# A change to a kernel

A Trainium2 kernel in raw Bass. Each change is traced through the code before it is run; then its result is given, and at the end why.

## The inputs

From the reference program:

~~~python
D_MODEL = 1024
BATCH = 1
SEQ = 1024
DEPTH = 1
CHUNK = 64
QBLOCK = 128
EPS = 1e-6
GLA_HEADS = 4
GLA_DK = 64
GLA_DV = 128
GLA_GATE_RANK = 16
GLA_GATE_NORMALIZER = 16.0
GLA_LOG_GATE_MIN = -1.0
MLA_HEADS = 8
MLA_Q_RANK = 256
MLA_KV_RANK = 128
MLA_NOPE = 64
MLA_ROPE = 32
MLA_V = 64
ROPE_BASE = 10000.0
GLA_QK_W = GLA_HEADS * GLA_DK
GLA_V_W = GLA_HEADS * GLA_DV
D_PROJ = 2 * GLA_QK_W + 2 * GLA_V_W + GLA_GATE_RANK + MLA_Q_RANK + MLA_KV_RANK + MLA_ROPE
D_MIX = GLA_V_W + MLA_HEADS * MLA_V
D_FF = 4 * D_MODEL
kernel_name = 'hymba_gla_mla_sqrelu_chunk_causal'
_drawn_inputs = setup_inputs
def setup_inputs(seed: int = 0) -> dict:
    key = jax.random.key(seed)
    ks = jax.random.split(key, 20)
    f32 = jnp.float32
    def w(k, shape, fan_in):
        return jax.random.normal(k, shape, f32) * fan_in ** -0.5
    def gain(k, shape):
        return 1.0 + 0.05 * jax.random.normal(k, shape, f32)
    x = jax.random.normal(ks[0], (BATCH, SEQ, D_MODEL), f32)
    offset = jax.random.randint(ks[1], (BATCH, 1), 0, 64, dtype=jnp.int32) * CHUNK
    positions = (offset + jnp.arange(SEQ, dtype=jnp.int32)[None, :]).astype(jnp.int32)
    return {
        'x': x,
        'positions': positions,
        'attn_norm': gain(ks[2], (DEPTH, D_MODEL)),
        'w_in': w(ks[3], (DEPTH, D_MODEL, D_PROJ), D_MODEL),
        'w_gate_up': w(ks[4], (DEPTH, GLA_GATE_RANK, GLA_QK_W), GLA_GATE_RANK),
        'b_gate': 0.1 * jax.random.normal(ks[5], (DEPTH, GLA_QK_W), f32),
        'gla_out_norm': gain(ks[6], (DEPTH, GLA_DV)),
        'q_a_norm': gain(ks[7], (DEPTH, MLA_Q_RANK)),
        'w_uq': w(ks[8], (DEPTH, MLA_Q_RANK, MLA_HEADS * (MLA_NOPE + MLA_ROPE)), MLA_Q_RANK),
        'kv_a_norm': gain(ks[9], (DEPTH, MLA_KV_RANK)),
        'w_ukv': w(ks[10], (DEPTH, MLA_KV_RANK, MLA_HEADS * (MLA_NOPE + MLA_V)), MLA_KV_RANK),
        'q_head_norm': gain(ks[11], (DEPTH, MLA_NOPE + MLA_ROPE)),
        'k_head_norm': gain(ks[12], (DEPTH, MLA_NOPE + MLA_ROPE)),
        'w_out': w(ks[13], (DEPTH, D_MIX, D_MODEL), D_MIX),
        'mlp_norm': gain(ks[14], (DEPTH, D_MODEL)),
        'w_up': w(ks[15], (DEPTH, D_MODEL, D_FF), D_MODEL),
        'w_down': w(ks[16], (DEPTH, D_FF, D_MODEL), D_FF),
    }
def setup_inputs(seed=0):
    import zlib
    import numpy as np
    out = dict(_drawn_inputs(seed))
    spreads = {}
    factors = {'b_gate': 15.71,
     'q_a_norm': 8.0,
     'kv_a_norm': 7.91,
     'q_head_norm': 8.0,
     'k_head_norm': 8.0,
     'w_gate_up': 7.217,
     'gla_out_norm': 8.0,
     'mlp_norm': 4.596}
    for name, (base, spread) in spreads.items():
        noise = np.random.default_rng([zlib.crc32(name.encode()), seed]).standard_normal(out[name].shape)
        drawn = base * np.exp(spread * noise) if base else spread * noise
        out[name] = jnp.asarray(drawn.astype(out[name].dtype))
    for name, factor in factors.items():
        out[name] = (out[name] * factor).astype(out[name].dtype)
    return out
~~~

## The kernel

This version passes the check below. Parts that the changes do not touch are left out, as marked.

~~~python
from contextlib import ExitStack
import concourse.bass as bass
from concourse import mybir
F32 = mybir.dt.float32
F32R = mybir.dt.float32r
I32 = mybir.dt.int32
ALU = mybir.AluOpType
ACT = mybir.ActivationFunctionType
AX = mybir.AxisListType
P = 128
T, D, FF = 1024, 1024, 4096
NB = T // P
KT = D // P
W = 512
NH = D // W
EPS = 1e-6
CHUNK = 64
GH, GDK, GDV, GR = 4, 64, 128, 16
GT = GH * GDK // P
GATE_NORM, LOG_GATE_MIN = 16.0, -1.0
MH, QR, KVR, NOPE, ROPE, MV = 8, 256, 128, 64, 32, 64
DQK = NOPE + ROPE
HALF = ROPE // 2
ROPE_BASE = 10000.0
SCALE = float(DQK) ** -0.5
# ... lines 26 to 33 left out
IN_GROUPS, OUT_GROUPS = 4, NH
# ... lines 35 to 40 left out
def layer(nc, x, positions, attn_norm, w_in, w_gate_up, b_gate, gla_out_norm, q_a_norm, w_uq,
          kv_a_norm, w_ukv, q_head_norm, k_head_norm, w_out, mlp_norm, w_up, w_down, out):
    x_d = x[0].rearrange("(b p) d -> b p d", p=P)
# ... lines 44 to 49 left out
    with ctx:
# ... lines 51 to 54 left out
        KB = 1024
        def at(name, shape, offset, dt=F32):
            return nc.alloc_sbuf_tensor_at(name, shape, dt, offset=base + offset)
        A, B, X, E, RAW, GB, C = 0, 64 * KB, 128 * KB, 160 * KB, 192 * KB, 200 * KB, 204 * KB
# ... lines 59 to 61 left out
        x0 = at("x0", [P, NB, D], X)
# ... lines 63 to 66 left out
        g_cum = at("g_cum", [P, GT, T], 120 * KB)
        g_log = at("g_log", [P, GT, T], 104 * KB)
# ... lines 69 to 87 left out
        gqk = at("gqk", [P, 2, DQK], GB)
# ... lines 89 to 97 left out
        g_q, g_k, g_qs, g_ks, g_ke, g_qf = (at(f"g_{name}", [P, 2, GT, P], 168 * KB + 2 * KB * n)
                                            for n, name in enumerate(("q", "k", "qs", "ks", "ke", "qf")))
        sc = at("sc", [P, GH, P], 180 * KB)
        state = at("state", [P, 2, GT, 2 * GDV], 182 * KB)
# ... lines 102 to 107 left out
        xs = at("xs", [P, NB, D], X)
        act_hi = at("act_hi", [P, FT, T], E, F32R)
        act_lo = at("act_lo", [P, FT, T], E + 16 * KB, F32R)
        xn2 = at("xn2", [P, 2, D], E + 24 * KB)
# ... lines 112 to 130 left out
        bg = small("bg", [P, GT])
# ... lines 132 to 134 left out
        decay = small("decay", [P, GT, NB])
# ... lines 136 to 148 left out
        x_in = [sem(f"x_in{b}") for b in range(NB)]
        raw_in = [sem(f"raw_in{s}") for s in range(RING)]
        gain_in, consts_in, phase_in, mla_w_in = sem("gain_in"), sem("consts_in"), sem("phase_in"), sem("mla_w_in")
# ... lines 152 to 155 left out
        xT_ready, ahi_done, alo_done = sem("xT_ready"), sem("ahi_done"), sem("alo_done")
        z_ready, z_out = sem("z_ready"), sem("z_out")
        gqk_ready, freq_ready = sem("gqk_ready"), sem("freq_ready")
# ... lines 159 to 161 left out
        logit_ready, logit_out, softplus_ready = sem("logit_ready"), sem("logit_out"), sem("softplus_ready")
# ... lines 163 to 177 left out
        zv_in, zg_in = sem("zv_in"), sem("zg_in")
        s_ready, max_ready, p_ready, rden_ready = sem("s_ready"), sem("max_ready"), sem("p_ready"), sem("rden_ready")
        pT_ready, pT_out, pT_out2, pv_done = sem("pT_ready"), sem("pT_out"), sem("pT_out2"), sem("pv_done")
        om_ready, omT_ready = sem("om_ready"), sem("omT_ready")
        m_mix_hi, m_mix_lo = sem("m_mix_hi"), sem("m_mix_lo")
        up_ready, up_bank_free, relu_ready = sem("up_ready"), sem("up_bank_free"), sem("relu_ready")
        acthi_done, actlo_done, y_ready, y_bank_free = sem("acthi_done"), sem("actlo_done"), sem("y_ready"), sem("y_bank_free")
        block = ctx.enter_context(nc.Block())
        def raw_value(q, k):
            n = 2 * q + k // RING + 1
            return 16 * n + (16 * (k // RING + 1) if isinstance(q, int) and q == 0 else 32)
        Q_UP = IN_GROUPS + OUT_GROUPS
        OUT_ORDER = [GH + i for i in range(MH // 2 - 1)] + [0, 1, 2] + [KT - 1, 3]
# ... lines 191 to 197 stand in the diff
        ORDER = [b for n in range(NB // 2) for b in (n, NB - 1 - n)]
        STEPS = [(h, b) for h in range(MH) for b in ORDER]
        SECOND = NB // 2
        def mix_due(h, n):
            if h == MH:
                return MH // 2 - 1, n
            return (h // 2 - 1, n // 2) if h % 2 == 0 and h >= 2 and n in (1, 3) else None
        def mix_part(p, half):
            last = p == MH // 2 - 1
            return GH + p, slice(half * W, (half + 1) * W), 5 if last and half else 1
        @block.sync
        def _(sp):
            def piece(q, k, src):
                if not (isinstance(q, int) and q == 0 and k < RING):
                    sp.wait_ge(wlo_done, KT * q + k - RING + 1)
                sp.dma_start(raw[:, k % RING, 0:src.shape[-1]], src).then_inc(raw_in[k % RING], 16)
            def in_piece(q, k):
                if q == 0:
                    piece(0, k, w_in_d[k, :, C_MLA:C_MLA + MLA_W])
                    sp.dma_start(raw[:, k % RING, MLA_W:ZM],
                                 w_in_d[k, :, C_GATE:C_GATE + GR]).then_inc(raw_in[k % RING], 16)
# ... lines 219 to 224 stand in the diff
                if h >= 2:
                    sp.wait_ge(s_ready, NB * (h - 1))
                sp.dma_start(m_qT[:, h % 2, :], q_d[h]).then_inc(head_in[h % 2], 16)
                sp.dma_start(m_kT[:, h % 2, :], k_d[h]).then_inc(head_in[h % 2], 16)
            def stores(s):
                if NB <= s < 3 * NB:
                    n = s - NB
                    sp.wait_ge(z_out, s + 1)
                    sp.dma_start(z_d[n // NB, n % NB], z_stage[:, n % 2, :]).then_inc(z_stored[n % 2], 16)
                b = prep(s, HEADS)
                if b is not None:
                    sp.wait_ge(qkv_out, b + 1)
                    sp.dma_start(v_d[b], v_stage[:, :]).then_inc(v_stored, 16)
                b = prep(s, HEADS_T)
                if b is not None:
                    blk = slice(b * P, (b + 1) * P)
                    sp.wait_ge(qT_out, b + 1)
                    sp.dma_start(q_d[:, :, blk].rearrange("h d t -> d h t"), q_stage[:, :, :]).then_inc(q_stored, 16)
                    sp.wait_ge(kT_out, b + 1)
                    sp.dma_start(k_d[:, :, blk].rearrange("h d t -> d h t"), k_stage[:, :, :]).then_inc(k_stored, 16)
                if s == START[-1] + HEADS_T:
                    sp.wait_ge(q_stored, 16 * NB)
                    sp.wait_ge(k_stored, 16 * NB)
                    sp.wait_ge(v_stored, 16 * NB)
                    head(0)
                    for n in range(2):
                        half = slice(n * NB // 2, (n + 1) * NB // 2)
                        sp.dma_start(m_v[:, half, :], v_d[half].rearrange("b p n -> p b n")).then_inc(v_in[n], 16)
                    head(1)
            for q in range(IN_GROUPS):
                if q + 1 < IN_GROUPS:
                    for k in range(RING + 2):
                        in_piece(q + 1, k)
                if q == 0:
                    sp.wait_ge(alo_done, 2 * NB)
                    sp.dma_start(m_uq[:, :, :], w_uq[0].rearrange("(k p) n -> p k n", p=P)).then_inc(mla_w_in, 16)
                    sp.dma_start(m_ukv[:, :], w_ukv[0]).then_inc(mla_w_in, 16)
                for b in range(NB - 1):
                    stores(NB * q + b)
                if q + 1 < IN_GROUPS:
                    for k in range(RING + 2, KT):
                        in_piece(q + 1, k)
                else:
                    for k in range(RING):
                        piece(IN_GROUPS, k, w_out_d[0, row_tile(IN_GROUPS, k)])
                stores(NB * q + NB - 1)
            sp.wait_ge(z_ready, NB * IN_GROUPS)
            for n in range(2):
                sp.wait_ge(z_stored[n], 16 * NB)
            sp.dma_start(zv[:, :, :], z_d[0].rearrange("b p n -> p b n")).then_inc(zv_in, 16)
            sp.dma_start(zg[:, :, :], z_d[1].rearrange("b p n -> p b n")).then_inc(zg_in, 16)
            for h in range(2, MH):
                head(h)
            for k in range(RING, KT):
                piece(IN_GROUPS, k, w_out_d[0, row_tile(IN_GROUPS, k)])
            sp.wait_ge(pv_done, len(STEPS))
            for i in range(2):
                for b in range(4 * i, 4 * i + 4):
                    sp.dma_start(xs[:, b, :], x_d[b]).then_inc(x_in[b], 16)
                for k in range(RING * i, RING * i + RING):
                    piece(IN_GROUPS + 1, k, w_out_d[1, row_tile(IN_GROUPS, k)])
            def mlp_pieces(g):
                for k in range(KT):
                    piece(Q_UP + 2 * g, k, w_up_d[g, k])
                for k in range(KT):
                    piece(Q_UP + 1 + 2 * g, k, w_down_d[g, k // NH, k % NH])
            with sp.Fori(0, FG) as g:
                mlp_pieces(g)
            for b in range(NB):
                sp.wait_ge(y_bank_free, 4 + 2 * NB * (FG - 1) + 2 * b + 2)
                sp.dma_start(out_d[b], xs[:, b, :]).then_inc(stored, 16)
            sp.wait_ge(stored, 16 * NB)
        @block.gpsimd
        def _(pool):
            steps = [0]
            def step(ins):
                steps[0] += 1
                ins.then_inc(pool_step, 1)
                pool.wait_ge(pool_step, steps[0])
            def rsqrt(dst, src, n, ready):
                step(pool.tensor_scalar(dst, src, 1.0 / n, EPS, ALU.mult, ALU.add))
# ... lines 306 to 324 left out
            step(pool.memset(ident[:, :], 0.0))
            pool.affine_select(out=ident[:, :], in_=ident[:, :], compare_op=ALU.not_equal, fill=1.0, base=0,
                               pattern=[[-1, P]], channel_multiplier=1).then_inc(ident_ready, 1)
            step(pool.memset(minus_half[:, :], -0.5))
# ... lines 329 to 332 left out
            x_rstd(2)
            pool.dma_start(ga[:, 0:2], q_a_norm[0].rearrange("(t p) -> p t", p=P)).then_inc(consts_in, 16)
            pool.dma_start(ga[:, 2:3], kv_a_norm[0].rearrange("(t p) -> p t", p=P)).then_inc(consts_in, 16)
            for b in range(3, NB):
                x_rstd(b)
            step(pool.memset(causal[:, :], 1))
            step(pool.affine_select(out=causal[:, :], in_=causal[:, :], compare_op=ALU.is_ge, fill=0.0,
                                    base=0, pattern=[[1, P]], channel_multiplier=-1))
            for i in range(HALF):
                last = pool.memset(freq[:, i:i + 1], float(ROPE_BASE ** (-2.0 * i / ROPE)))
            last.then_inc(freq_ready, 1)
            pool.memset(ones[:, :], 1.0).then_inc(ones_ready, 1)
            pool.wait_ge(xn_ready, NB)
            pool.dma_start(gqk[:, 0, :], q_head_norm[0].partition_broadcast(P)).then_inc(phase_in, 16)
# ... lines 347 to 356 stand in the diff
                b = prep(s, LATENTS_T)
                if b is not None:
                    if b >= 2:
                        pool.wait_ge(headT_ready, 2 * (b - 1))
                    else:
                        pool.wait_ge(alo_done, 2 * NB)
                    pool.wait_ge(z_out, b + 1)
                    pool.tensor_copy(m_qk[:, b % 2, MH:2 * MH, NOPE:DQK],
                                     zm[:, b, QR + KVR:MLA_W].unsqueeze(1).broadcast_to([P, MH, ROPE])).then_inc(kpe_ready, 1)
                b = prep(s, HEAD_SUMS)
                if b is not None:
                    pool.wait_ge(h_ss_ready, b + 1)
                    rsqrt(h_rs[:, :], h_ss[:, :], 1.0, h_rs_ready)
            pool.wait_ge(wlo_done, KT)
            for q in range(IN_GROUPS):
                for b in range(NB):
                    if q + 1 < IN_GROUPS and b in (0, NB - 1):
# ... lines 374 to 376 left out
            pool.wait_ge(z_ready, NB * IN_GROUPS)
# ... lines 378 to 380 left out
            def decays(c):
                pool.wait_ge(qkT_out, c + 1)
                pool.wait_ge(g_exp, 4 * c + 3)
                pool.tensor_tensor(g_ke[:, c % 2, :, :], g_ke[:, c % 2, :, :], g_k[:, c % 2, :, :],
                                   ALU.mult).then_inc(ke_ready, 1)
                pool.wait_ge(g_exp, 4 * c + 4)
                pool.tensor_tensor(g_qf[:, c % 2, :, :], g_qf[:, c % 2, :, :], g_q[:, c % 2, :, :],
                                   ALU.mult).then_inc(qf_ready, 1)
# ... lines 389 to 397 left out
            for k in range(KT - 1):
                low_part(IN_GROUPS, k)
            out_rstd(NB - 1)
            low_part(IN_GROUPS, KT - 1)
            pool.wait_ge(omT_ready, MH)
            pool.dma_start(gain[:, :], mlp_norm[0].partition_broadcast(P)).then_inc(gain_in, 16)
            for k in range(KT):
                low_part(IN_GROUPS + 1, k)
# ... lines 406 to 417 left out
        def _(act):
            steps = [0]
            def step(ins):
                steps[0] += 1
                ins.then_inc(act_step, 1)
                act.wait_ge(act_step, steps[0])
            def copy(dst, src, scale=1.0):
                return act.activation(dst, src, ACT.Copy, scale=scale)
# ... lines 426 to 442 left out
            def square_x(r, b):
                if NB * r + b:
                    act.wait_ge(ssq_ready, NB * r + b)
                act.activation(ps[:, 6:8, :].rearrange("p a n -> p (a n)"), (xs if r else x0)[:, b, :], ACT.Square,
                               accum_out=ssq[:, r, b:b + 1]).then_inc(ssq_ready, 1)
            def norm_hi(r, b):
                for j in range(2):
                    n = 2 * (NB * r + b) + j
                    act.wait_ge(xT_ready, n + 1)
                    copy(a_hi[:, 4 * j:4 * j + 4, b * P:(b + 1) * P], bank4(4 + j)).then_inc(ahi_done, 1)
            def x_load(b):
                act.dma_start(x0[:, b, :], x_d[b]).then_inc(x_in[b], 16)
            def x_square(b):
                act.wait_ge(x_in[b], 16)
                square_x(0, b)
            def behind(s):
                if s == NB:
                    act.wait_ge(rope_arg, 1)
                    act.activation(sin[:, :, :], sin[:, :, :], ACT.Sin).then_inc(rope_ready, 1)
                    act.activation(cos[:, :, :], cos[:, :, :], ACT.Sin).then_inc(rope_ready, 1)
                b = prep(s, HEADS_T)
                if b is not None:
                    act.wait_ge(headT_ready, 2 * b + 1)
                    if b >= 1:
# ... lines 467 to 473 stand in the diff
                        if b or i:
                            act.wait_ge(c_ss_ready, 2 * b + i)
                        act.activation(junk[:, 0:n], zm[:, b, c:c + n], ACT.Square, scale=float(n) ** -0.5,
                                       accum_out=c_ss[:, b, i:i + 1]).then_inc(c_ss_ready, 1)
                b = prep(s, LATENTS_T)
                if b is not None:
                    if b == 0:
                        act.wait_ge(alo_done, 2 * NB)
                        act.wait_ge(consts_in, 64)
                    act.wait_ge(cT_ready, b + 1)
                    for i in range(3):
                        last = copy(m_cT[:, i, :], ps[:, 4, i * P:(i + 1) * P], ga[:, i:i + 1])
                    last.then_inc(cT_out, 1)
# ... lines 487 to 490 left out
                b = prep(s, HEADS)
                if b is not None:
                    qk = m_qk[:, b % 2, :, :]
                    act.wait_ge(qkv_ready, b + 1)
                    if b >= 1:
                        act.wait_ge(v_stored, 16 * b)
                    for i in range(2):
                        copy(qk[:, 4 * i:4 * i + 4, :], ps[:, 4 + i, 0:4 * DQK].rearrange("p (h d) -> p h d", d=DQK))
                    for i in range(2):
                        h = 4 * i
                        kv = bank4(6 + i)
                        copy(qk[:, MH + h:MH + h + 4, 0:NOPE], kv[:, :, 0:NOPE])
                        last = copy(v_stage[:, h * MV:(h + 4) * MV].rearrange("p (h d) -> p h d", d=MV), kv[:, :, NOPE:NOPE + MV])
                    last.then_inc(qkv_out, 1)
                    act.wait_ge(qkv_out, b + 1)
                    act.wait_ge(kpe_ready, b + 1)
# ... lines 507 to 519 stand in the diff
                in_high_part(0, k)
            x_load(2)
            norm_hi(0, 0)
            x_square(1)
            for k in range(4, KT):
                in_high_part(0, k)
            x_load(3)
            for b in range(NB):
                if b + 4 < NB:
                    x_load(b + 4)
                if b + 2 < NB:
                    x_square(b + 2)
                if b + 1 < NB:
                    norm_hi(0, b + 1)
# ... lines 534 to 540 left out
            for q in range(1, IN_GROUPS):
                for b in range(NB):
                    if q == 2:
# ... lines 544 to 546 left out
                        act.activation(tanh_g[:, :], ps[:, b % 4, :], ACT.Tanh, scale=0.5).then_inc(tanh_ready, 1)
                    if q + 1 < IN_GROUPS and b in (0, NB - 1):
# ... lines 549 to 551 left out
            def gla_exps(c):
# ... lines 553 to 555 left out
                copy(g_q[:, c % 2, :, :], bank4(7)[:, 0:GT, :], float(GDK) ** -0.5)
                copy(g_k[:, c % 2, :, :], bank4(7)[:, GT:2 * GT, :]).then_inc(qkT_out, 1)
                cum = g_cum[:, :, c * P:(c + 1) * P]
                act.wait_ge(from_mid, c + 1)
                act.activation(g_ks[:, c % 2, :, :], g_qs[:, c % 2, :, :], ACT.Exp, scale=-1.0).then_inc(g_exp, 1)
                act.wait_ge(g_exp, 4 * c + 1)
                act.activation(g_qs[:, c % 2, :, :], g_qs[:, c % 2, :, :], ACT.Exp).then_inc(g_exp, 1)
                act.wait_ge(to_last, c + 1)
                act.activation(g_ke[:, c % 2, :, :], g_ke[:, c % 2, :, :], ACT.Exp).then_inc(g_exp, 1)
                act.activation(decay[:, :, c], cum[:, :, P - 1], ACT.Exp)
                act.activation(g_qf[:, c % 2, :, :], cum, ACT.Exp).then_inc(g_exp, 1)
# ... lines 567 to 583 left out
            def exp(i):
# ... lines 585 to 589 left out
                act.activation(m_p[:, i % 2, 0:nk], ps[:, 2 * (i % 2):2 * (i % 2) + 2, :].rearrange("p a n -> p (a n)")[:, 0:nk],
                               ACT.Exp, bias=m_nm[:, i % 2:i % 2 + 1],
# ... lines 592 to 596 left out
            def out_high_part(k):
                if row_tile(IN_GROUPS, k) < 4:
                    act.wait_ge(og_ready, row_tile(IN_GROUPS, k) + 5)
                high_part(IN_GROUPS, k)
            act.wait_ge(cum_ready, GT)
# ... lines 602 to 605 left out
            exp(0)
            for i, (h, b) in enumerate(STEPS):
                turn = i % NB
                if i + 1 < len(STEPS):
                    exp(i + 1)
                act.wait_ge(pT_ready, 2 * i + 1)
                if i >= 2:
                    act.wait_ge(pv_done, i - 1)
                n = min(b + 1, 4)
                copy(m_pT[:, i % 2, 0:n, :], bank4(4)[:, 0:n, :]).then_inc(pT_out, 1)
                if mix_due(h, turn):
                    mla_mix_hi(*mix_due(h, turn))
                gla(h, turn)
                if h == MH - 1 and turn < KT - 1:
# ... lines 620 to 627 stand in the diff
            for k in range(KT):
                high_part_at(0, 0, k)
            for b in range(NB):
                act.wait_ge(z_out, NB * (Q_UP - 1) + b + 1)
                square_x(1, b)
                if b == NB - 1:
                    act.sem_inc(up_bank_free, 4)
                if b >= 1:
                    norm_hi(1, b - 1)
            norm_hi(1, NB - 1)
            act.wait_ge(z_ready, NB * Q_UP)
            for k in range(KT):
                high_part_at(1, 0, k)
            def group(g, last):
# ... lines 642 to 660 left out
        def _(dve):
            steps = [0]
            def step(ins):
                steps[0] += 1
                ins.then_inc(dve_step, 1)
                dve.wait_ge(dve_step, steps[0])
            def stt(out_, in0, scalar, in1, op0, op1):
                return dve.scalar_tensor_tensor(out=out_, in0=in0, scalar=scalar, in1=in1, op0=op0, op1=op1)
            def norm_x(r, b, src, dst):
                dve.wait_ge(rstd_ready, NB * r + b + 1)
                stt(dst, src[:, b, :], rstd[:, r, b:b + 1], gain[:, :], ALU.mult, ALU.mult).then_inc(xn_ready, 1)
# ... lines 672 to 678 left out
            def rotary_angles():
                dve.wait_ge(consts_in, 64)
                dve.wait_ge(freq_ready, 1)
                step(dve.tensor_copy(rk[:, :, 0], pos[:, :]))
                for i in range(1, HALF):
                    last = dve.tensor_scalar(rk[:, :, i], rk[:, :, 0], freq[:, i:i + 1], None, ALU.mult)
                step(last)
                for table, quarter in ((sin, 0.0), (cos, 0.25)):
                    step(dve.tensor_scalar(table[:, :, :], rk[:, :, :], 1.0 / TWO_PI, quarter, ALU.mult, ALU.add))
                    step(dve.tensor_scalar(table[:, :, :], table[:, :, :], ROUND, -ROUND, ALU.add, ALU.add))
                    step(stt(rt[:, :, :], table[:, :, :], -TWO_PI_A, rk[:, :, :], ALU.mult, ALU.add))
                    step(stt(rt[:, :, :], table[:, :, :], -TWO_PI_B, rt[:, :, :], ALU.mult, ALU.add))
                    step(stt(rt[:, :, :], table[:, :, :], -TWO_PI_C, rt[:, :, :], ALU.mult, ALU.add))
                    step(dve.tensor_scalar(rt[:, :, :], rt[:, :, :], quarter * TWO_PI, PI_SAFE, ALU.add, ALU.min))
# ... lines 693 to 695 left out
                    else:
                        step(last)
            def tile_out(s):
# ... lines 699 to 708 left out
                elif q == 2:
                    dve.wait_ge(phase_in, 64)
                    dve.wait_ge(tanh_ready, b + 1)
                    step(stt(z_stage[:, n % 2, :], tanh_g[:, :], 1.0, tile, ALU.add, ALU.mult))
                    g4 = z_stage[:, n % 2, :].rearrange("p (h v) -> p h v", h=GH)
                    stt(g4, g4, 0.5, gn[:, :].unsqueeze(1).broadcast_to([P, GH, GDV]), ALU.mult, ALU.mult).then_inc(z_out, 1)
                else:
                    dve.wait_ge(cum_ready, GT)
                    dve.tensor_copy(zqk[:, b, :], tile).then_inc(z_out, 1)
            def head_norms(b):
                qk = m_qk[:, b % 2, :, :]
                dve.wait_ge(h_rs_ready, b + 1)
                step(dve.tensor_tensor(qk, qk, h_rs[:, :].unsqueeze(2).broadcast_to([P, 2 * MH, DQK]), ALU.mult))
                dve.wait_ge(gqk_ready, 1)
                for i in range(2):
                    part = qk[:, i * MH:(i + 1) * MH, :]
                    last = dve.tensor_tensor(part, part, gqk[:, i, :].unsqueeze(1).broadcast_to([P, MH, DQK]), ALU.mult)
                step(last)
                dve.wait_ge(rope_ready, 2)
                pair = qk[:, :, NOPE:DQK].rearrange("p h (a i) -> p h a i", a=2)
                c = cos[:, b, :].unsqueeze(1).unsqueeze(1).broadcast_to([P, 2 * MH, 2, HALF])
                s = sin[:, b, :].unsqueeze(1).unsqueeze(1).broadcast_to([P, 2 * MH, 2, HALF])
                dve.tensor_tensor(m_rc[:, :, :, :], pair, c, ALU.mult)
                step(dve.tensor_tensor(m_rs[:, :, :, :], pair, s, ALU.mult))
# ... lines 733 to 739 stand in the diff
                step(dve.tensor_scalar(g_log[:, t, :], g_log[:, t, :], 1.0 / GATE_NORM, LOG_GATE_MIN, ALU.mult, ALU.max))
                for b in range(NB):
                    blk = slice(b * P, (b + 1) * P)
                    last = dve.tensor_tensor_scan(g_cum[:, t, blk], ones[:, :], g_log[:, t, blk], 0.0, ALU.mult, ALU.add)
                last.then_inc(cum_ready, 1)
            def behind(s):
                b = prep(s, HEADS_T)
                if b is not None:
                    dve.wait_ge(headT_ready, 2 * b + 2)
                    if b >= 1:
                        dve.wait_ge(k_stored, 16 * b)
                    dve.tensor_copy(k_stage[:, 0:4, :], bank4(6, DQK))
                    dve.tensor_copy(k_stage[:, 4:8, :], bank4(7, DQK)).then_inc(kT_out, 1)
                b = prep(s, LATENTS)
                if b is not None:
                    dve.wait_ge(c_rs_ready, b + 1)
                    dve.tensor_scalar(zm[:, b, 0:QR], zm[:, b, 0:QR], c_rs[:, b, 0:1], None, ALU.mult)
                    dve.tensor_scalar(zm[:, b, QR:QR + KVR], zm[:, b, QR:QR + KVR], c_rs[:, b, 1:2], None,
                                      ALU.mult).then_inc(c_ready, 1)
                if s == LOGITS:
                    for n in range(2 * GT):
                        t, i = n // 2, n % 2
# ... lines 762 to 769 stand in the diff
                    if b >= 1:
                        dve.wait_ge(h_rs_ready, b)
                    dve.tensor_reduce(h_ss[:, :], m_sq[:, :, :], AX.X, ALU.add).then_inc(h_ss_ready, 1)
                b = prep(s, HEAD_NORMS)
                if b is not None:
                    head_norms(b)
            def first_low_part(k):
                dve.wait_ge(whi_done, k + 1)
                dve.tensor_tensor(wi_lo[:, k, 0:ZM], raw[:, k % RING, 0:ZM], wi_hi[:, k, 0:ZM].bitcast(F32),
                                  ALU.subtract).then_inc(wlo_done, 1)
            dve.wait_ge(gain_in, 16)
            norm_x(0, 0, x0, x0[:, 0, :])
            for k in range(RING):
                first_low_part(k)
            norm_lo(0, 0)
            norm_x(0, 1, x0, x0[:, 1, :])
            for k in range(RING, KT):
                first_low_part(k)
            for b in range(NB):
                if b + 2 < NB:
                    norm_x(0, b + 2, x0, x0[:, b + 2, :])
# ... lines 791 to 794 left out
            for s in range(NB, NB * IN_GROUPS):
# ... lines 796 to 799 left out
            def gla_decays(c):
                cum = g_cum[:, :, c * P:(c + 1) * P]
                if c >= 2:
                    dve.wait_ge(o_ready, c - 1)
                dve.tensor_tensor(g_qs[:, c % 2, :, :], cum, cum[:, :, CHUNK - 1:CHUNK].broadcast_to([P, GT, P]),
                                  ALU.subtract).then_inc(from_mid, 1)
                dve.tensor_tensor(g_ke[:, c % 2, :, :], cum[:, :, P - 1:P].broadcast_to([P, GT, P]), cum,
                                  ALU.subtract).then_inc(to_last, 1)
            def gla_decayed(c):
                dve.wait_ge(qkT_out, c + 1)
                dve.wait_ge(g_exp, 4 * c + 2)
                dve.tensor_tensor(g_qs[:, c % 2, :, :], g_qs[:, c % 2, :, :], g_q[:, c % 2, :, :], ALU.mult).then_inc(qs_ready, 1)
                dve.tensor_tensor(g_ks[:, c % 2, :, :], g_ks[:, c % 2, :, :], g_k[:, c % 2, :, :], ALU.mult).then_inc(qs_ready, 1)
            def gla_mask(c, odd):
# ... lines 814 to 818 left out
                dve.copy_predicated(sc[:, odd::2, :], causal[:, :].unsqueeze(1).broadcast_to([P, GT, P]),
                                    bank4(7)[:, 0:GT, :]).then_inc(sc_ready, 1)
            def gla_state(c):
# ... lines 822 to 826 left out
                for t in range(GT):
                    for s in range(2):
# ... lines 829 to 831 left out
                        last = stt(state[rows, (c + 1) % 2, t, own], state[rows, c % 2, t, own],
                                   decay[rows, t, c:c + 1], kv, ALU.mult, ALU.add)
# ... lines 834 to 839 left out
            def gla_out(c):
# ... lines 841 to 845 left out
                step(dve.tensor_tensor(og[:, :, :], bank4(7), g_rs[:, :].unsqueeze(2).broadcast_to([P, GH, GDV]), ALU.mult))
                g4 = zg[:, c, :].rearrange("p (h v) -> p h v", h=GH)
                dve.tensor_tensor(og[:, :, :], og[:, :, :], g4, ALU.mult).then_inc(og_ready, 1)
# ... lines 849 to 865 left out
            def row_max(i):
# ... lines 867 to 870 left out
                step(dve.memset(s[0:CHUNK, nk - CHUNK:nk], MASKED))
# ... lines 872 to 874 left out
            def head_out(h):
# ... lines 876 to 883 left out
                dve.tensor_tensor(om[:, :, (h % 2) * MV:(h % 2 + 1) * MV], ps[:, 6, :].rearrange("p (b v) -> p b v", b=NB),
                                  m_rden[:, :].unsqueeze(2).broadcast_to([P, NB, MV]), ALU.mult).then_inc(om_ready, 1)
# ... lines 886 to 908 left out
                gla(h, turn)
            gla_sums(NB - 1)
            head_out(MH - 1)
            mla_mix_lo(*mix_due(MH, 0))
            gla_out(NB - 1)
            mla_mix_lo(*mix_due(MH, 1))
            gla_lo(NB - 1)
            def residual(n, b):
                m = NB * (IN_GROUPS + n) + b
                dve.wait_ge(z_ready, m + 1)
                if n == 0:
                    dve.wait_ge(x_in[b], 32)
                xh = xs[:, b, n * W:(n + 1) * W]
                dve.tensor_tensor(xh, ps[:, m % 4, :], xh, ALU.add).then_inc(z_out, 1)
# ... lines 923 to 938 stand in the diff
            def group(g):
                for j in range(2 * FT):
                    half, f = divmod(j, FT)
                    cols = slice(half * W, (half + 1) * W)
                    dve.wait_ge(acthi_done, 2 * FT * g + j + 1)
                    dve.tensor_tensor(relu[:, j % 2, :], relu[:, j % 2, :], relu[:, j % 2, :],
                                      ALU.mult).then_inc(relu_ready, 1)
                    dve.wait_ge(relu_ready, 2 * FT * g + j + 1)
                    dve.tensor_tensor(act_lo[:, f, cols], relu[:, j % 2, :], act_hi[:, f, cols].bitcast(F32),
                                      ALU.subtract).then_inc(actlo_done, 1)
                for t in range(2 * NB):
                    b, n = t // 2, t % 2
                    dve.wait_ge(y_ready, 2 * NB * g + t + 1)
                    xh = xs[:, b, n * W:(n + 1) * W]
# ... lines 953 to 956 left out
        def _(pe):
            def mm(dst, lhsT, rhs, start, stop):
                return pe.matmul(dst, lhsT, rhs, start=start, stop=stop)
            def split_product(dst, hi, lo, rhs_hi, rhs_lo, first, last):
                mm(dst, hi, rhs_hi, first, False)
                mm(dst, hi, rhs_lo, False, False)
                return mm(dst, lo, rhs_hi, False, last)
            def norm_T(r, b, src):
                pe.wait_ge(xn_ready, NB * r + b + 1)
                for j in range(2):
                    n = 2 * (NB * r + b) + j
                    if n >= 2:
                        pe.wait_ge(alo_done, n - 1)
# ... lines 970 to 982 stand in the diff
                    last = split_product(ps[:, n % 4, 0:width], a_hi[:, k, blk], a_lo[:, k, blk],
                                         wi_hi[:, w, 0:width], wi_lo[:, w, 0:width], k == 0, k == KT - 1)
                    if b == NB - 1 and k < KT - 1:
                        last.then_inc(slice_free, 1)
                last.then_inc(z_ready, 1)
            def project(q, b, between=None):
                n = NB * q + b
                blk = slice(b * P, (b + 1) * P)
                pe.wait_ge(z_out, n - 3)
# ... lines 992 to 998 stand in the diff
                        pe.wait_ge(g_mix_lo, b + 1)
                    if q == IN_GROUPS and tile == KT - 1:
                        pe.wait_ge(m_mix_lo, MH - 1 if b < NB // 2 else MH)
                    if b == 0:
                        pe.wait_ge(wlo_done, KT * q + k + 1)
                    last = split_product(ps[:, n % 4, :], a_hi[:, tile, blk], a_lo[:, tile, blk],
                                         w_hi[q % 2][:, tile, :], w_lo[q % 2][:, tile, :], k == 0, k == KT - 1)
                last.then_inc(z_ready, 1)
            def behind(s):
                b = prep(s, HEADS_T)
                if b is not None:
                    pe.wait_ge(qk_ready, b + 1)
                    pe.wait_ge(qkv_out, min(b + 2, NB))
                    if b == 0:
                        pe.wait_ge(logit_out, 4)
# ... lines 1014 to 1020 left out
                b = prep(s, LATENTS_T)
                if b is not None:
# ... lines 1023 to 1032 left out
                b = prep(s, HEADS)
                if b is not None:
# ... lines 1035 to 1048 left out
                    last.then_inc(qkv_ready, 1)
                if s == GATE_T:
                    pe.wait_ge(z_out, NB)
                    pe.wait_ge(qkv_out, 1)
                    for b in range(NB):
                        last = pe.transpose(bank4(5 + b // 4, GR)[:, b % 4, :], zm[:, b, MLA_W:ZM], ident[:, :])
                    last.then_inc(gateT_ready, 1)
                if s == LOGITS:
                    pe.wait_ge(qkv_out, 2)
                    pe.wait_ge(phase_in, 64)
                    for n in range(2 * GT):
                        t, i = n // 2, n % 2
                        mm(ps[:, 4 + n, :], wgate[:, t * P:(t + 1) * P], zgateT[:, i * W:(i + 1) * W],
                           True, True).then_inc(logit_ready, 1)
# ... lines 1063 to 1072 stand in the diff
                    in_project(q, b)
                    behind(NB * q + b)
            def gla_qkT(c):
                if c >= 1:
                    pe.wait_ge(state_ready, c)
                for i in range(2 * GT):
                    last = pe.transpose(bank4(7)[:, i, :], zqk[:, c, i * P:(i + 1) * P], ident[:, :])
                last.then_inc(qkT_ready, 1)
            def gla_scores(c, odd):
                rows = slice(odd * GDK, (odd + 1) * GDK)
                for t in range(GT):
                    last = mm(bank4(7)[:, t, :], g_ks[rows, c % 2, t, :], g_qs[rows, c % 2, t, :], True, True)
                last.then_inc(scT_ready, 1)
            def gla(c, n):
# ... lines 1087 to 1096 left out
                if n == 4:
                    pe.wait_ge(sc_ready, 2 * c + 1)
                    if c + 1 < NB:
                        pe.wait_ge(ke_ready, c + 1)
                        for t in range(GT):
                            last = pe.transpose(bank4(7)[:, GT + t, :], g_ke[:, c % 2, t, :], ident[:, :])
                        last.then_inc(keT_ready, 1)
                    gla_scores(c, 1)
                if n == 5 and c + 1 < NB:
# ... lines 1106 to 1108 left out
                    for t in range(GT):
# ... lines 1110 to 1114 left out
                if n == 7:
# ... lines 1116 to 1120 left out
                    for t in range(GT):
# ... lines 1122 to 1177 left out
            pe.wait_ge(z_out, NB * IN_GROUPS)
# ... lines 1179 to 1181 left out
            scores(0)
            scores(1)
            for i, (h, b) in enumerate(STEPS):
                turn = i % NB
                if i + 2 < len(STEPS):
                    scores(i + 2)
                p_transposes(i)
                if i >= 1:
                    values(i - 1)
                if mix_due(h, turn):
                    mix_T(*mix_due(h, turn))
                gla(h, turn)
            values(len(STEPS) - 1)
# ... lines 1195 to 1207 stand in the diff
                    if first and j == 0:
                        pe.wait_ge(alo_done, 2 * NB + NB)
                    if first and j == 1:
                        norm_T(1, NB - 1, xn2[:, (NB - 1) % 2, :])
                    if first and j == FT:
                        pe.wait_ge(alo_done, 4 * NB)
                    cols = slice(half * W, (half + 1) * W)
                    pe.wait_ge(up_bank_free, 2 * FT * g + j + 1)
                    for k in range(KT):
                        if j == 0:
                            pe.wait_ge(wlo_done, 2 * KT * g + KT * Q_UP + k + 1)
                        wh = w_hi[0][:, k, f * P:(f + 1) * P]
                        wl = w_lo[0][:, k, f * P:(f + 1) * P]
# ... lines 1221 to 1259 left out
~~~

## The check

Each version is built for the chip and then run in the instruction-level simulator with its race detector on. The run must end, and the outputs must be finite and agree with the reference within bounds. A version can fail by a data race, a semaphore race, a deadlock, NaN or inf, wrong values, a read of memory that it has not written, or a refusal by the build. The simulator fills memory that was never written with NaN and refuses most reads of bytes that still belong to an earlier tile. The race detector takes semaphore waits and drains, with what follows from them, as order. Queue order serves between TensorE's matmuls and transposes, except in the row-tile case below; on another engine it does not order a compute instruction's write after an earlier compute instruction's read, whatever the distance. It also counts as data races, when nothing orders them, two engines on one PSUM bank and 32-partition quadrant, reads included; two matmuls from different row tiles of one tiling mode into one bank and quadrant; and two Pool instructions in which different Q7 cores both read or both write the same 16 partitions, the cores being counted from each operand's start partition. A wait on an engine's compute instruction covers its earlier compute instructions. Most reads of SBUF or PSUM bytes last written under another tensor's name are refused, padding included.

## Change 1, to the kernel above

~~~diff
--- before.py
+++ after.py
@@ -191,7 +191,7 @@
         def row_tile(q, k):
             return OUT_ORDER[k] if IN_GROUPS <= q < Q_UP else k
         START = [NB - 2 + 5 * b // 2 for b in range(NB)]
-        LATENTS, LATENTS_T, HEADS, HEAD_SUMS, HEAD_NORMS, HEADS_T = -1, 1, 2, 3, 4, 6
+        LATENT_SUMS, LATENTS, LATENTS_T, HEADS, HEAD_SUMS, HEAD_NORMS, HEADS_T = -1, 0, 1, 2, 3, 4, 6
         def prep(s, stage):
             return START.index(s - stage) if s - stage in START else None
         GATE_T, LOGITS = NB + 1, NB + 3
@@ -219,6 +219,7 @@
                 else:
                     c = (C_V, C_G, C_QK)[q - 1]
                     piece(q, k, w_in_d[k, :, c:c + W])
+            sp.dma_start(x0[:, 0, :], x_d[0]).then_inc(x_in[0], 16)
             for k in range(KT):
                 in_piece(0, k)
             def head(h):
@@ -347,10 +348,11 @@
             pool.dma_start(gqk[:, 1, :], k_head_norm[0].partition_broadcast(P)).then_inc(phase_in, 16)
             pool.dma_start(gn[:, :], gla_out_norm[0].partition_broadcast(P)).then_inc(phase_in, 16)
             pool.dma_start(wgate[:, :], w_gate_up[0]).then_inc(phase_in, 16)
-            pool.wait_ge(phase_in, 64)
-            pool.tensor_scalar(gqk[:, 0, :], gqk[:, 0, :], SCALE, None, ALU.mult).then_inc(gqk_ready, 1)
             def behind(s):
-                b = prep(s, LATENTS)
+                if s == NB - 1:
+                    pool.wait_ge(phase_in, 64)
+                    pool.tensor_scalar(gqk[:, 0, :], gqk[:, 0, :], SCALE, None, ALU.mult).then_inc(gqk_ready, 1)
+                b = prep(s, LATENT_SUMS)
                 if b is not None:
                     pool.wait_ge(c_ss_ready, 2 * b + 2)
                     rsqrt(c_rs[:, b, :], c_ss[:, b, :], 1.0, c_rs_ready)
@@ -467,7 +469,7 @@
                         act.wait_ge(q_stored, 16 * b)
                     copy(q_stage[:, 0:4, :], bank4(4, DQK))
                     copy(q_stage[:, 4:8, :], bank4(5, DQK)).then_inc(qT_out, 1)
-                b = prep(s, LATENTS)
+                b = prep(s, LATENT_SUMS)
                 if b is not None:
                     act.wait_ge(z_out, b + 1)
                     for i, (c, n) in enumerate(((0, QR), (QR, KVR))):
@@ -507,13 +509,12 @@
                     if b >= 1:
                         act.wait_ge(h_ss_ready, b)
                     act.activation(m_sq[:, :, :], qk, ACT.Square, scale=float(DQK) ** -0.5).then_inc(sq_ready, 1)
-                if s - 1 - LOGITS in range(GT):
-                    t = s - 1 - LOGITS
-                    act.wait_ge(logit_out, 2 * t + 2)
-                    step(act.activation(g_cum[:, t, :], g_log[:, t, :], ACT.Abs))
-                    step(act.activation(g_cum[:, t, :], g_cum[:, t, :], ACT.Exp, scale=-1.0))
-                    act.activation(g_cum[:, t, :], g_cum[:, t, :], ACT.Ln, bias=1.0).then_inc(softplus_ready, 1)
-            x_load(0)
+                if s == LOGITS + 1:
+                    act.wait_ge(logit_out, 2 * GT)
+                    step(act.activation(g_cum[:, :, :], g_log[:, :, :], ACT.Abs))
+                    step(act.activation(g_cum[:, :, :], g_cum[:, :, :], ACT.Exp, scale=-1.0))
+                if s == LOGITS + 2:
+                    act.activation(g_cum[:, :, :], g_cum[:, :, :], ACT.Ln, bias=1.0).then_inc(softplus_ready, 1)
             x_load(1)
             x_square(0)
             for k in range(4):
@@ -620,8 +621,8 @@
                     out_high_part(turn)
             for half in range(2):
                 mla_mix_hi(*mix_due(MH, half))
+            out_high_part(KT - 1)
             gla_mix_hi(NB - 1)
-            out_high_part(KT - 1)
             for k in range(KT):
                 high_part(IN_GROUPS + 1, k)
             act.wait_ge(z_ready, NB * (IN_GROUPS + 1))
@@ -733,7 +734,7 @@
                 dve.tensor_tensor(pair[:, :, 0, :], m_rc[:, :, 0, :], m_rs[:, :, 1, :], ALU.subtract)
                 dve.tensor_tensor(pair[:, :, 1, :], m_rs[:, :, 0, :], m_rc[:, :, 1, :], ALU.add).then_inc(qk_ready, 1)
             def gate_sums(t):
-                dve.wait_ge(softplus_ready, t + 1)
+                dve.wait_ge(softplus_ready, 1)
                 if t == 0:
                     dve.wait_ge(ones_ready, 1)
                 step(stt(g_log[:, t, :], g_log[:, t, :], 0.0, g_cum[:, t, :], ALU.min, ALU.subtract))
@@ -762,8 +763,8 @@
                         dve.wait_ge(logit_ready, n + 1)
                         dve.tensor_scalar(g_log[:, t, i * W:(i + 1) * W], ps[:, 4 + n, :], bg[:, t:t + 1], None,
                                           ALU.add).then_inc(logit_out, 1)
-                if s - 2 - LOGITS in range(GT):
-                    gate_sums(s - 2 - LOGITS)
+                if s - 3 - LOGITS in range(GT):
+                    gate_sums(s - 3 - LOGITS)
                 b = prep(s, HEAD_SUMS)
                 if b is not None:
                     dve.wait_ge(sq_ready, b + 1)
@@ -923,16 +924,15 @@
             for b in range(NB):
                 residual(0, b)
             dve.wait_ge(gain_in, 32)
-            for b in range(NB):
-                residual(1, b)
+            for b in range(NB + 1):
                 if b >= 1:
                     if b - 1 >= 2:
                         dve.wait_ge(xT_ready, 2 * (NB + b - 2))
                     norm_x(1, b - 1, xs, xn2[:, (b - 1) % 2, :])
-                if b >= 2:
+                if 2 <= b < NB:
                     norm_lo(1, b - 2)
-            dve.wait_ge(xT_ready, 2 * (NB + NB - 2))
-            norm_x(1, NB - 1, xs, xn2[:, (NB - 1) % 2, :])
+                if b < NB:
+                    residual(1, b)
             norm_lo(1, NB - 2)
             norm_lo(1, NB - 1)
             dve.sem_inc(y_bank_free, 4)
@@ -970,13 +970,15 @@
                     for i in range(4):
                         last = pe.transpose(bank4(4 + j)[:, i, :], src[:, (4 * j + i) * P:(4 * j + i + 1) * P], ident[:, :])
                     last.then_inc(xT_ready, 1)
-            def in_project(q, b):
+            def in_project(q, b, between=None):
                 n = NB * q + b
                 blk = slice(b * P, (b + 1) * P)
                 width = ZM if q == 0 else W
                 if n >= 4:
                     pe.wait_ge(z_out, n - 3)
                 for k in range(KT):
+                    if between is not None and k == KT // 2:
+                        between()
                     if b == 0:
                         pe.wait_ge(wlo_done, KT * q + k + 1)
                     w = (KT * q + k) % SLICES
@@ -992,7 +994,7 @@
                 if q == IN_GROUPS and b == 1:
                     pe.wait_ge(m_mix_lo, MH - 1)
                 for k in range(KT):
-                    if between is not None and k == 3:
+                    if between is not None and k == KT - 3:
                         between()
                     tile = row_tile(q, k)
                     if q == IN_GROUPS and tile == 0:
@@ -1063,10 +1065,10 @@
             pe.wait_ge(ident_ready, 1)
             norm_T(0, 0, x0[:, 0, :])
             for b in range(NB):
-                if b + 1 < NB:
+                if 1 <= b < NB - 1:
                     norm_T(0, b + 1, x0[:, b + 1, :])
                 pe.wait_ge(alo_done, 2 * b + 2)
-                in_project(0, b)
+                in_project(0, b, (lambda: norm_T(0, 1, x0[:, 1, :])) if b == 0 else None)
                 behind(b)
             for q in range(1, IN_GROUPS):
                 for b in range(NB):
@@ -1195,13 +1197,13 @@
             def last_mixes():
                 for half in range(2):
                     mix_T(*mix_due(MH, half))
+            def last_output():
                 gla(NB, 2)
             for n in range(NH):
                 for b in range(NB):
-                    project(IN_GROUPS + n, b, last_mixes if n == b == 0 else None)
-                    if n == NH - 1 and b >= 2:
-                        norm_T(1, b - 2, xn2[:, b % 2, :])
-            norm_T(1, NB - 2, xn2[:, NB % 2, :])
+                    project(IN_GROUPS + n, b, {(0, 0): last_mixes, (0, 1): last_output}.get((n, b)))
+                    if n == NH - 1 and b >= 1:
+                        norm_T(1, b - 1, xn2[:, (b - 1) % 2, :])
             def group(g, first):
                 for j in range(2 * FT):
                     half, f = divmod(j, FT)
~~~

### Trace

1. The diff, in order.
 - Stage table: `LATENT_SUMS` takes -1 and `LATENTS` becomes 0.
 - Sync: it loads x0 block 0, raising x_in[0], in place of ScalarE.
 - Pool: the gqk scaling moves to `s == NB - 1`, and the sums use `LATENT_SUMS`.
 - ScalarE: squares use `LATENT_SUMS`. The softplus covers both g_log tiles, with Ln one step later and one `softplus_ready`. `out_high_part(KT - 1)` comes before `gla_mix_hi(NB - 1)`.
 - VectorE: gate_sums waits 1 and runs at LOGITS+3. The residual/norm loop is reordered.
 - TensorE: `in_project` gets `between` at k=4, `project` moves it to k=5, norm_T moves, and last_output is split off.

2. Stages. START is 6, 8, 11, 13, 16, 18, 21, 23. Sums run at 5, 7, 10, ..., 22, latents at 6, 8, ..., 23, and latent transposes at 7, 9, ..., 24. For b=0, ScalarE at s=5 waits `z_out, b + 1` = 1 and raises c_ss_ready to 2. Pool at s=5 waits 2 and gives c_rs_ready. VectorE at s=6 waits 1. Does the in-place scaling of zm race with the squares? c_rs_ready follows c_ss_ready, which follows the squares, so the write is ordered. Pool's s-1 work needs VectorE only up to s-1 (h_ss at the same s), so the later VectorE wait closes no cycle. For b=7 the steps are 22 and 23, inside 32.

3. x0 block 0. ScalarE still does `act.wait_ge(x_in[b], 16)` before the square. VectorE's norm follows rstd, which follows that square. x_in[0] reaches 32 only from sync's own later load behind pv_done. The residual's wait for 32 is unaffected.

4. gqk. Four phase_in DMAs give 64, and all are issued before `behind`. Pool's scale at s=7 waits 64. Its reader does `dve.wait_ge(gqk_ready, 1)` at s=10. Could another engine have relied on Pool's early wait? TensorE's logits and VectorE's q==2 tiles each wait `phase_in, 64` themselves. Closed there.

5. Softplus. At s=12 ScalarE waits `logit_out, 2 * GT` = 4, and VectorE's four adds at s=11 supply it. Abs and Exp are in `step`, so the Exp has completed before Ln at s=13, even though other ScalarE work lies between. Ln raises softplus_ready to 1. gate_sums(0) at s=14 and gate_sums(1) at s=15 both wait 1, and one Ln covers both tiles. g_cum tile 1 was formerly written behind the same count of 4, though its write moves one step earlier. What else aliases 120–128 KB is in left-out lines. q==3 output waits `cum_ready, GT` at s=24 or later.
 Can ScalarE stall at s=13 on VectorE's gate wait? Heads b=2 needs h_ss_ready 2 (VectorE s=11) and kpe_ready 3 (Pool s=12), both before s=14.

6. First projection. `norm_T(0, 1)` sits inside in_project(0,0) at k=4, before the wait for wlo_done 5. It needs xn_ready 2 and alo_done 1 and 2. VectorE runs low parts 0–3, norm_lo(0,0), norm_x(0,1), and only then parts 4–7. norm_x(0,1) depends on ScalarE's `x_square(1)`, which follows norm_hi(0,0) and precedes high parts 4–7. TensorE reaches k=4 with wlo_done 4, so nothing circles. The transposes write banks 4 and 5 while the accumulation stays open in bank 0. The Trainium skill's PSUM page puts the clearing of written bits at one bank, so the open sum survives. Then b=1..6 issue norm_T(0,2)..norm_T(0,7), and all eight are present.

7. The turn to the output projection. OUT_ORDER is 4, 5, 6, 0, 1, 2, 7, 3. In project(4,0) `between` runs at k=5, after tiles 4, 5, 6, 0, 1. Tile 7 at k=6 waits m_mix_lo 7, and tile 3 at k=7 waits wlo_done 40. Does moving out_high_part(7) deadlock? It waits og_ready 8, so the chain is: mix_T both halves at k=5; ScalarE mla_mix_hi both; VectorE mla_mix_lo half 0, then gla_out(7) giving og_ready 8; ScalarE high part 7; Pool low part 7; TensorE k=7. gla_out's statistic comes from `out_rstd(NB - 1)`, which Pool issues before its last low part. No link needs gla(NB,2), which now lies in project(4,1). With the old ScalarE order it would have been needed, so the two edits belong together.

8. project(4,1) first waits m_mix_lo 7, and its tile 0 waits g_mix_lo 2. At k=5 last_output transposes og. ScalarE's gla_mix_hi(7) and VectorE's gla_lo(7) follow, giving g_mix_lo 8, first required by b=7. z_out is needed beyond 32 only at b=4 (33), by which time VectorE has left gla_lo(7). Which bank takes the og transposes is left out. The base version kept bank 0 open during it and then wrote banks 1, 2 and 3 with no g_mix_lo 8 wait before b=7, which argues for banks 4–7. Bank 1's half-0 mix is released by the m_mix_lo 7 wait at b=1.
 High part 7 writes w_hi tile 3 earlier, still behind og_ready 8. Nothing printed shows og under that tile.

9. The VectorE loop. b=0: residual(1,0). b=1: norm_x(1,0), residual(1,1). Middle trip b=4: wait xT_ready 20, norm_x(1,3), norm_lo(1,2), residual(1,4). b=7: norm_x(1,6), norm_lo(1,5), residual(1,7). b=8: norm_x(1,7), then norm_lo 6 and 7. Is the norm's read of the residual ordered on one engine? rstd comes through ScalarE's square, after z_out for that residual, so yes.
 Reuse of xn2: at b=4 count 20 is norm_T(1,1), which read slot 1; norm_x(1,3) rewrites slot 1. Correct. At b=8 the wait is 28, given by norm_T(1,5).

10. TensorE at b issues project(5,b) and then norm_T(1,b-1) on slot (b-1)%2, for blocks 0..6; block 7 remains at `first and j == 1`. norm_T(1,b-1) needs norm_x(1,b-1) and norm_lo(1,b-2), both ahead of residual(1,b) on VectorE. norm_lo(1,b-2) needs norm_hi(1,b-2), which ScalarE runs in trip b-1 after square_x(1,b-1), and that needs only residual(1,b-1). project(5,b) waits z_out 37+b, met by older residuals. No cycle. norm_hi overwrites a_hi block b-1 only after its transposes, hence after project(5,b-1) read it.
 xn2 is now first written after z_ready 41 instead of 42. og and state are read by TensorE work before project(5,0), which z_ready 41 covers.

11. Group start. up_bank_free gets its 4 after z_out 48, as before, so residual(1,7) has left banks 0–3. alo_done 24 and 32 are reached by norm_lo(1,3) and norm_lo(1,7). y_bank_free still follows norm_lo(1,7).

12. Weighing. No printed line gives a cycle, a lost wait or a wrong slot. The riskiest new access is ScalarE's earlier write of w_hi tile 3, ahead of the og transposes; `act.wait_ge(og_ready, row_tile(IN_GROUPS, k) + 5)` closes it. The remaining doubt is in left-out aliasing and loop bodies. The forecast is a pass.

Verdict before the run: it passes the check (chance of passing: 86 in 100).

### Result

The version passed the check.

## Why change 1 passed

A near version deadlocked:

~~~text
DeadlockException: Deadlock detected!
simulate(): machine quiescent with 14 timeline(s) still parked — deadlock:
  Core 0: ACT waits for PE, PE waits for PL, PL waits for ACT.
  The program has branches, so an instruction said to be still to come may never run.
  Core 0: ACT is stuck at I-1925 (Activation, kernel.py:427): ogT_ready (Sem162) is 7 and must be >= 8. PE I-6127 (Matmult, kernel.py:1092) would add 1, but comes 22 instructions after I-6102, where PE is stuck.
  Core 0: PE is stuck at I-6102 (Matmult, kernel.py:959): wlo_done (Sem122) is 39 and must be >= 40. PL I-816 (TensorTensor, kernel.py:310) would add 1, but PL is stuck at it; 40 more instructions would add to it.
[cut]
~~~

From that version to this one:

~~~diff
--- before.py
+++ after.py
@@ -622,6 +622,6 @@
             for half in range(2):
                 mla_mix_hi(*mix_due(MH, half))
+            out_high_part(KT - 1)
             gla_mix_hi(NB - 1)
-            out_high_part(KT - 1)
             for k in range(KT):
                 high_part(IN_GROUPS + 1, k)
~~~

The easiest place to break it is the turn into the output projection. This change moves `gla(NB, 2)` from `last_mixes`, inside `project(IN_GROUPS, 0)`, to `last_output`, inside `project(IN_GROUPS, 1)`. The last weight slice of the first projection, k=7, must therefore become ready without the transposes of `gla(NB, 2)`. TensorE waits there for `pe.wait_ge(wlo_done, KT * q + k + 1)` = 40. Pool's `low_part(IN_GROUPS, KT - 1)` supplies that count after ScalarE's `out_high_part(KT - 1)`. The line that keeps it right is `out_high_part(KT - 1)` standing before `gla_mix_hi(NB - 1)`: its printed wait is og_ready 8, which VectorE's `gla_out(NB - 1)` gives.

The near version has only these two lines in the other order. Its message shows ACT stuck with ogT_ready at 7 of 8, likely in `gla_mix_hi(NB - 1)`. PE's I-6127, which would raise it, comes 22 instructions after I-6102, where PE waits with wlo_done at 39 of 40. PL's I-816 would add that one, but PL waits for ACT. The cycle is in the message: ACT on PE, PE on PL, PL on ACT. The rule, from code and message, is that an engine issues its stream in order, so a wait must not stand ahead of the work its own release needs. The run settles this only in the simulator; a chip run is not run.

The trace in hindsight. Step 7 decided it: it follows the chain to "TensorE k=7", finds that "No link needs gla(NB,2)", and says that "With the old ScalarE order it would have been needed". The near version's wlo_done 39 of 40 and ogT_ready 7 of 8 confirm that chain. Step 12 says that the og_ready wait closes the earlier w_hi write: og_ready 8 puts that write after `gla_out(NB - 1)`, not after the og transposes, and nothing printed shows og under that tile. The pass settles, for the simulator, the doubts about left-out lines: step 5's aliases of g_cum and step 8's bank for the og transposes, which was inferred from the base version. Step 12 names the earlier w_hi write as riskiest, though the wait cycle of step 7 is what the near version met.

To carry over. When a change moves work on one engine past another slice of its stream, trace for every other engine whether a wait on that moved work now stands ahead of what that slice needs, and check that the orders of the two engines were changed together.
